# A change to a kernel

A Trainium2 kernel in raw Bass. Each change is traced through the code before it is run; then its result is given, and at the end why.

## The inputs

From the reference program:

~~~python
D_MODEL = 2048
BATCH = 1
SEQ = 256
DEPTH = 2
DEC_BATCH = 8
DEC_SEQ = 1
PAST_LEN = 2048
PAGE_SIZE = 128
N_EVEN = (DEPTH + 1) // 2
N_ODD = DEPTH // 2
HEAD_DIM = 128
H_A = D_MODEL // (2 * HEAD_DIM)
DK_A = HEAD_DIM
DV_A = HEAD_DIM
H_B = D_MODEL // (2 * HEAD_DIM)
DH_B = HEAD_DIM
MOBA_BLOCK = 256
MOBA_TOPK = 3
MOBA_QCHUNK = 16
ROT_DIM = DH_B // 4
ROPE_THETA = 500000.0
H_C = 8
DK_C = D_MODEL // H_C
DV_C = D_MODEL // H_C
RET_THETA = 10000.0
SCAN_CHUNK = 64
D_FF = 256 * ((8 * D_MODEL // 3 + 255) // 256)
CONV_W = 3
EPS = 1e-6
A_W = H_A * DK_A
B_W = H_B * DH_B
EVEN_IN = 4 * A_W + 3 * B_W
ODD_IN = 2 * H_C * DK_C + 2 * H_C * DV_C
PAGES_PER_BLOCK = MOBA_BLOCK // PAGE_SIZE
kernel_name = 'hgrn2_moba_retention_convffn_step'
_drawn_inputs = setup_inputs
def setup_inputs(seed: int = 0) -> dict:
    key = jax.random.key(seed)
    ks = jax.random.split(key, 24)
    f32 = jnp.float32
    n_pages = PAST_LEN // PAGE_SIZE
    used = DEC_BATCH * n_pages
    n_pool = used + max(1, used // 4)
    def nrm(k, shape, s):
        return jax.random.normal(k, shape, f32) * s
    perm = jax.random.permutation(ks[0], n_pool)
    page_table = perm[:used].reshape(DEC_BATCH, n_pages).astype(jnp.int32)
    return {
        'x_prompt': nrm(ks[1], (BATCH, SEQ, D_MODEL), 1.0),
        'x_sample': nrm(ks[2], (DEC_BATCH, DEC_SEQ, D_MODEL), 1.0),
        'cache_k': nrm(ks[3], (N_EVEN, n_pool, PAGE_SIZE, H_B, DH_B), 1.0),
        'cache_v': nrm(ks[4], (N_EVEN, n_pool, PAGE_SIZE, H_B, DH_B), 1.0),
        'page_table': page_table,
        'state_hgrn': nrm(ks[5], (N_EVEN, DEC_BATCH, H_A, DK_A, DV_A), 0.5),
        'state_ret': nrm(ks[6], (N_ODD, DEC_BATCH, H_C, DK_C, DV_C), 1.0),
        'state_conv': nrm(ks[7], (DEPTH, DEC_BATCH, CONV_W - 1, D_FF), 1.0),
        'norm_mix': 1.0 + nrm(ks[8], (DEPTH, D_MODEL), 0.05),
        'norm_ffn': 1.0 + nrm(ks[9], (DEPTH, D_MODEL), 0.05),
        'norm_final': 1.0 + nrm(ks[10], (D_MODEL,), 0.05),
        'w_in_even': nrm(ks[11], (N_EVEN, D_MODEL, EVEN_IN), D_MODEL ** -0.5),
        'w_out_even': nrm(ks[12], (N_EVEN, A_W + B_W, D_MODEL), (A_W + B_W) ** -0.5),
        'gn_hgrn': 1.0 + nrm(ks[13], (N_EVEN, A_W), 0.05),
        'lb_hgrn': nrm(ks[14], (N_EVEN, A_W), 0.5),
        'w_in_odd': nrm(ks[15], (N_ODD, D_MODEL, ODD_IN), D_MODEL ** -0.5),
        'w_out_odd': nrm(ks[16], (N_ODD, H_C * DV_C, D_MODEL), (H_C * DV_C) ** -0.5),
        'gn_ret': 1.0 + nrm(ks[17], (N_ODD, H_C * DV_C), 0.05),
        'w_ffn_in': nrm(ks[18], (DEPTH, D_MODEL, 2 * D_FF), D_MODEL ** -0.5),
        'conv_w': nrm(ks[19], (DEPTH, CONV_W, D_FF), CONV_W ** -0.5),
        'conv_b': nrm(ks[20], (DEPTH, D_FF), 0.01),
        'w_ffn_out': nrm(ks[21], (DEPTH, D_FF, D_MODEL), D_FF ** -0.5),
    }
def setup_inputs(seed=0):
    import zlib
    import numpy as np
    out = dict(_drawn_inputs(seed))
    spreads = {}
    factors = {'conv_b': 7.269}
    for name, (base, spread) in spreads.items():
        noise = np.random.default_rng([zlib.crc32(name.encode()), seed]).standard_normal(out[name].shape)
        drawn = base * np.exp(spread * noise) if base else spread * noise
        out[name] = jnp.asarray(drawn.astype(out[name].dtype))
    for name, factor in factors.items():
        out[name] = (out[name] * factor).astype(out[name].dtype)
    return out
~~~

## The kernel

This version passes the check below. Parts that the changes do not touch are left out, as marked.

~~~python
from contextlib import ExitStack
import numpy as np
import concourse.bass as bass
from concourse import mybir
F32 = mybir.dt.float32
F32R = mybir.dt.float32r
I32 = mybir.dt.int32
ALU = mybir.AluOpType
ACT = mybir.ActivationFunctionType
AX_X = mybir.AxisListType.X
P = 128
SEQ, DEC = 256, 8
TOK = SEQ + DEC
# ... lines 14 to 16 left out
HEADS = 8
# ... lines 18 to 39 left out
Z_QB, Z_KB, Z_VB, Z_QA, Z_FA, Z_IA, Z_GA = (HEADS * n for n in range(7))
ZE = 7 * HEADS
# ... lines 42 to 44 left out
class Steps:
    def __init__(self, sem, names):
        self.sem, self.names, self.K = sem, list(names), len(names)
        self.index = {n: k + 1 for k, n in enumerate(self.names)}
        assert len(self.index) == self.K
        self.next = 0
    def start(self, engine):
        engine.sem_inc(self.sem, 1)
    def one(self, name):
        assert self.names[self.next % self.K] == name, (self.names[self.next % self.K], name)
        self.next += 1
        return 1
    def at(self, name, turn=0):
        return turn * self.K + (1 + self.index[name])
    def before(self, turn):
        return turn * self.K + 1
class Phase:
    def __init__(self, kind, weights, first, tiles, ktu, src, t0):
        self.kind, self.w, self.first, self.n, self.ktu, self.src, self.t0 = kind, weights, first, tiles, ktu, src, t0
# ... lines 64 to 66 left out
def hybrid_step(nc, x_in, vecs, conv_state, w_even_in, w_even_out, w_odd_in, w_odd_out, w_f0_in, w_f0_o0, w_f0_o1,
# ... lines 68 to 71 left out
    with ctx:
        def sb(name, shape, dt=F32, stack=ctx):
            return stack.enter_context(nc.sbuf_tensor(name, shape, dt))
        def sem(name):
            return ctx.enter_context(nc.semaphore(name))
# ... lines 77 to 114 left out
        with ExitStack() as part:
            def se(name, shape, dt=F32):
                return sb(name, shape, dt, part)
            ze = se("ze", [P, ZE, TOK])
# ... lines 119 to 122 left out
            ropeb = se("ropeb", [32, 2, TOK])
            rt = se("rt", [32, 2, TOK])
            perm = se("perm", [32, 32])
# ... lines 126 to 216 left out
        def add(kind, w, first, tiles, ktu, src):
            phases.append(Phase(kind, w, first, tiles, ktu, src, phases[-1].end() if phases else 0))
            return phases[-1]
        E_IN = add("z_even", w_even_in, 0, ZE, 4, hA)
# ... lines 221 to 246 left out
        NV = Steps(sem("norm_vector"), ["lo", "sum"])
        NA = Steps(sem("norm_scalar"), ["square", "hi"])
        IV = Steps(sem("root_vector"), ["var", "n1", "n2", "rstd"])
        IA = Steps(sem("root_scalar"), ["ln", "rough"])
        FV = Steps(sem("ffn_vector"), ["a_prompt", "c1", "c2", "c3", "u_prompt", "u_sample", "hid_lo"])
        FA = Steps(sem("ffn_scalar"), ["history", "new_p", "new_s", "silu", "hid_hi"])
        y_ready, y_stored = sem("y_ready"), sem("y_stored")
        ab_cleared = sem("ab_cleared")
# ... lines 255 to 260 stand in the diff
        k_used, s_saved = sem("k_used"), sem("s_saved")
        kv_stored = sem("kv_stored")
        BV = Steps(sem("attn_vector"), ["masked", "max0", "max1", "negmax", "recip", "p0", "p1", "o_lo"])
        BA = Steps(sem("attn_scalar"), ["exp0", "exp1", "v_rows", "pT", "o_hi"])
        BP = Steps(sem("attn_tensor"), ["scores", "v_turned", "p_turned", "o"])
        GV = Steps(sem("hgrn_gates_vector"),
                   ["ls", "mxf", "cum", "c", "dk"] + [f"d{l}{s}" for l in range(LEVELS) for s in "lr"] + ["qe"])
        GA = Steps(sem("hgrn_gates_scalar"), ["abs", "exp", "ln", "ka", "fg", "dke", "levels"])
        gates_squashed = sem("gates_squashed")
        HV = Steps(sem("hgrn_vector"),
                   ["qdec", "vm", "qm"] + [f"{w}{c}" for c in range(2) for w in ("pra", "prb", "fold_a", "fold_b", "att")] + [ "s1", "s2", "s3", "s4"] + [f"sn{b}" for b in range(DEC)] + ["var", "n1", "n2", "rstd", "og", "gated", "o_lo"])
        HA = Steps(sem("hgrn_scalar"),
                   ["v_rows", "k_rows", "kv8", "ebl", "eb", "so8", "o_p", "o_s", "square", "lnv", "rough", "o_hi"])
        HP = Steps(sem("hgrn_tensor"),
# ... lines 275 to 278 left out
        SV = Steps(sem("sel_vector"), SVn)
        SA = Steps(sem("sel_scalar"), ["own", "G", "exp", "oexp"])
        SP_ = Steps(sem("sel_tensor"), ["own", "gates", "mxT", "mxb", "den"])
# ... lines 282 to 284 left out
        TV = Steps(sem("tail_vector"), ["pv", "sum", "lo"])
        TA = Steps(sem("tail_scalar"), ["hi"])
        QV = Steps(sem("ret_vector"),
# ... lines 288 to 290 left out
        QA = Steps(sem("ret_scalar"), ["silu", "v_rows", "kv0", "kv1", "kv2", "kv3", "o_p", "sfin", "ro0", "ro1", "ro2", "ro3", "o_s", "square", "lnv", "rough", "o_hi"])
        QP = Steps(sem("ret_tensor"), ["v_turned", "att", "k_turned", "t8", "o", "sfin", "kv0_0", "kv0_1", "kv0_2", "kv0_3",
# ... lines 293 to 295 left out
        XV, NFA = Steps(sem("final_sum"), ["sum"]), sem("final_square")
# ... lines 297 to 311 left out
        def _(sp):
# ... lines 313 to 315 left out
            def hgrn_states():
                sp.wait_ge(lo_done, 4 * ZE)
                for h in range(HEADS):
# ... lines 319 to 322 left out
                    sp.wait_ge(HV.sem, HV.at("s4", h))
# ... lines 324 to 337 left out
            def load_pair(p, i):
                for half in range(4):
                    n = p.ktu * P
                    row = i * 2 + (p.first + half // 2)
                    if not (isinstance(i, int) and p is phases[0] and i == 0):
                        row = row if isinstance(i, int) else sp.snap(row)
                        sp.wait_ge(lo_done, i * 8 + (p.u0 + 2 * half + 2 - SLOTS))
# ... lines 345 to 347 left out
                    sp.dma_start(raw[:, 2 * half:2 * half + 2, 0:n], src).then_inc(raw_landed[half], 16)
# ... lines 349 to 361 left out
        def _(pe):
            mm, tr = nc.tensor.matmul, nc.tensor.transpose
            for steps in (BP, HP, SP_, QP):
                steps.start(pe)
            def stream_tile(p, i, j, last_k=None):
                bank = st[j][:, 0:TOK]
                if not (isinstance(i, int) and p.t0 + 2 * i + j < 2):
                    pe.wait_ge(tile_free, 2 * i + (p.t0 + j - 1))
                for k in range(4):
                    pe.wait_ge(lo_done, 8 * i + (p.u0 + 4 * j + k + 1))
                    for q in range(p.ktu):
                        kt, c = k * p.ktu + q, slice(q * P, (q + 1) * P)
                        hi, lo = whi[:, 4 * j + k, c], wlo[:, 4 * j + k, c]
                        first, last = kt == 0, kt == 4 * p.ktu - 1
                        if p is E_IN and isinstance(i, int) and i == 0 and j == 0:
                            pe.wait_ge(first_lo, kt + 1)
                        if last_k is not None and last:
                            pe.wait_ge(NV.sem, NV.at("lo", MT * last_k - 1))
                        mm(bank, hi, p.src[0][:, kt, :], start=first, stop=False)
                        mm(bank, hi, p.src[1][:, kt, :], start=False, stop=False)
                        ins = mm(bank, lo, p.src[0][:, kt, :], start=False, stop=last)
                    ins.then_inc(unit_used, 1)
            def stream(p, a, b):
                with pe.Fori(a, b) as i:
                    for j in range(2):
                        stream_tile(p, i, j)
            def norm_sum(n):
                if n < 4:
                    pe.wait_ge(NV.sem, NV.before(MT * n))
                    pe.wait_ge(NA.sem, NA.before(MT * n))
                else:
                    pe.wait_ge(XV.sem, XV.before(MT))
                mm(m[5][:, 0:TOK], ones[:, :], acc[:, :], start=True, stop=True).then_inc(norm_summed, 1)
            def stream_under_norm(p, n):
                pe.wait_ge(NV.sem, NV.before(MT * n - 1))
                pe.wait_ge(NA.sem, NA.before(MT * n - 1))
                stream_tile(p, 0, 0, last_k=n)
# ... lines 399 to 411 stand in the diff
                q_, k_ = ze[:, Z_QB + h, :], ze[:, Z_KB + h, :]
                mm(st[1][:, 0:P], q_[:, 0:P], k_[:, 0:P], start=True, stop=False, skip_group_check=True)
                mm(st[1][:, P:384], q_[:, P:SEQ], k_[:, 0:SEQ], start=False, stop=True, skip_group_check=True)\
                    .then_inc(BP.sem, BP.one("scores"))
            def attention_values(h):
                pe.wait_ge(BV.sem, BV.at("masked", h))
                for c in range(2):
                    ins = tr(st[1][:, c * P:(c + 1) * P], ze[:, Z_VB + h, c * P:(c + 1) * P], ident[:, :])
                ins.then_inc(BP.sem, BP.one("v_turned"))
            def attention_weights(h):
                pe.wait_ge(BV.sem, BV.at("p1", h))
# ... lines 423 to 426 left out
            def attention_out(h):
                pe.wait_ge(BA.sem, BA.at("pT", h))
                mm(st[1][:, 0:SEQ], vtok[:, 0, :], pT[:, 0:SEQ], start=True, stop=False, skip_group_check=True)
                mm(st[1][:, P:SEQ], vtok[:, 1, :], pT[:, SEQ:384], start=False, stop=True, skip_group_check=True)\
                    .then_inc(BP.sem, BP.one("o"))
            def value_pages(b, first, last):
                if first == 0:
# ... lines 434 to 436 left out
                for g in range(first, last):
                    n = PAGES * b + g
                    pe.wait_ge(v_landed[n % VSLOTS], 16 * (n // VSLOTS + 1))
                    for j in range(4):
                        ins = mm(st[0][32 * j:32 * j + 8, 0:2 * P], Pb[:, g * HEADS:(g + 1) * HEADS], v_slot(n)[:, j * 2 * P:(j + 1) * 2 * P],
# ... lines 442 to 451 left out
            def hgrn_head(h):
# ... lines 453 to 464 left out
                tr(m[5][0:8, P:2 * P], ze[:, Z_IA + h, SEQ:TOK], ident[:, :]).then_inc(HP.sem, HP.one("t8"))
                pe.wait_ge(GV.sem, GV.before(h + 1))
# ... lines 467 to 476 left out
                pe.wait_ge(HV.sem, HV.at("att1", h))
# ... lines 478 to 507 left out
            def retention_stage(h, par, stage):
# ... lines 509 to 516 left out
                elif stage == 1:
                    pe.wait_ge(QV.sem, QV.at("kx2", h))
# ... lines 519 to 532 left out
                elif stage == 2:
                    pe.wait_ge(QV.sem, QV.at("att", h))
# ... lines 535 to 541 left out
                    pe.wait_ge(QV.sem, QV.at("k1", h))
# ... lines 543 to 547 left out
                    pe.wait_ge(QV.sem, QV.at("vm", h))
                    sample_updates(0, (1, 2, 5, 0))
                elif stage == 3:
                    pe.wait_ge(QV.sem, QV.at("s0_3", h))
# ... lines 552 to 554 left out
                elif stage == 4:
                    pe.wait_ge(QV.sem, QV.at("s1_3", h))
                    sample_out(1).then_inc(QP.sem, QP.one("so"))
                elif stage == 5:
                    pe.wait_ge(QA.sem, QA.at("ro3", h))
                    for e in range(2):
                        ins = mm(m[0][:, e * 8:(e + 1) * 8], ro4[:, e * P:(e + 1) * P], eye4[:, :], start=(e == 0), stop=(e == 1),
# ... lines 562 to 564 left out
                    for e in range(2):
                        ins = mm(m[1][:, 0:TOK], ones[:, :], roT[:, e, :], start=(e == 0), stop=(e == 1))
                    ins.then_inc(QP.sem, QP.one("ssum"))
                elif stage == 6:
                    pe.wait_ge(QA.sem, QA.at("square", h))
                    for e in range(2):
                        ins = mm(m[2][:, 0:TOK], ones[:, :], kr[:, e, :], start=(e == 0), stop=(e == 1))
                    ins.then_inc(QP.sem, QP.one("vsum"))
            def sample_updates(d, banks):
                for q in range(4):
                    r = slice(32 * q, 32 * q + 8)
                    mm(m[banks[q]][:, :], rkv[r, d * P:(d + 1) * P], rvm[r, :, :], start=True, stop=True, tile_position=(32 * q, 0))\
                        .then_inc(QP.sem, QP.one(f"kv{d}_{q}"))
            def sample_out(d):
                for b in range(DEC):
                    c = 32 * (b % 4)
                    ins = mm(m[3][c:c + 8, 0:RK], rqm[:, d, b, :], R0[:, d, b, :], start=(b < 4 and d == 0),
                             stop=(b >= 4 and d == 1), tile_position=(0, c))
                return ins
            pe.wait_ge(consts_set, 1)
            pe.wait_ge(const_landed, 16 * N_CONST)
            for j in range(2):
                stream_tile(E_IN, 0, j)
                if j == 0:
                    pe.wait_ge(first_squares, 4)
                    for t in range(MT):
# ... lines 591 to 622 stand in the diff
            mm(m[0][:, 0:64], ones[:, :], qk[:, :, :], start=True, stop=True).then_inc(SP_.sem, SP_.one("own"))
            Sv = S[:, :, :, :].rearrange("p b (j two) h -> p b j two h", two=2)
            for k in range(2):
                ins = mm(m[1][:, :], ones[:, :], Sv[:, :, :, k, :], start=(k == 0), stop=(k == 1))
            ins.then_inc(SP_.sem, SP_.one("gates"))
            pe.wait_ge(SV.sem, SV.at("tmax"))
            tr(m[2][0:64, 0:P], mxt[:, :, :].rearrange("p b h -> p (b h)"), ident[:, :]).then_inc(SP_.sem, SP_.one("mxT"))
            pe.wait_ge(SV.sem, SV.at("diag"))
            mm(m[3][:, 0:64], ones[0:64, :], dg[:, :], start=True, stop=True).then_inc(SP_.sem, SP_.one("mxb"))
            pe.wait_ge(SV.sem, SV.at("tsum"))
            mm(m[4][:, 0:64], ones[:, :], mxt[:, :, :], start=True, stop=True).then_inc(SP_.sem, SP_.one("den"))
# ... lines 634 to 636 left out
            pe.wait_ge(BV.sem, BV.before(HEADS))
            pe.wait_ge(BA.sem, BA.before(HEADS))
            pe.wait_ge(HV.sem, HV.before(HEADS))
            pe.wait_ge(HA.sem, HA.before(HEADS))
            pe.wait_ge(TV.sem, TV.before(1))
            pe.wait_ge(TA.sem, TA.before(1))
            stream(E_OUT, 0, MT // 2)
            for p in F0:
                if p.src is not hB:
                    pe.wait_ge(FV.sem, FV.before(p.need))
                if p is F0[0]:
                    stream_under_norm(p, 1)
                else:
                    stream(p, 0, p.n // 2)
            def project(h, s):
                stream_tile(O_IN, h * (ZH // 2) + s // 2, s % 2)
            pe.wait_ge(NV.sem, NV.before(MT * 2 - 1))
            pe.wait_ge(NA.sem, NA.before(MT * 2 - 1))
            stream_tile(O_IN, 0, 0, last_k=2)
# ... lines 656 to 670 left out
            pe.wait_ge(QV.sem, QV.before(HEADS))
            pe.wait_ge(QA.sem, QA.before(HEADS))
            stream(O_OUT, 0, MT // 2)
            for p in F1:
                if p.src is not hB:
                    pe.wait_ge(FV.sem, FV.before(p.need))
# ... lines 677 to 682 left out
        def _(act):
# ... lines 684 to 688 left out
            def hi_tile(p, i, j):
                for k in range(4):
                    if k % 2 == 0:
                        act.wait_ge(raw_landed[2 * j + k // 2], 16 * i + 16 * (p.u0 // 8 + 1))
                    if not (isinstance(i, int) and p.u0 + 8 * i == 0):
                        act.wait_ge(unit_used, 8 * i + (p.u0 + 4 * j + k + 1 - SLOTS))
                    n = p.ktu * P
                    A(whi[:, 4 * j + k, 0:n], raw[:, 4 * j + k, 0:n], ACT.Copy).then_inc(hi_done, 1)
# ... lines 697 to 705 left out
            def evac(p, i, j):
                t = 2 * i + j
                if p.kind.startswith("out_"):
                    n, g = p.norm
                    act.wait_ge(tile_free, t + (p.t0 + 1))
                    if p.kind == "out_final":
                        act.wait_ge(XV.sem, XV.before(t))
                        A(sq[:, :], tile(x, t), ACT.Square).then_inc(NFA, 1)
                    else:
                        norm_tile(n, t, g, hB if p.kind == "out_norm_hB" else hA)
                elif p.kind.startswith("ffn") and j == 0:
                    pair = i + p.pair0
                    act.wait_ge(FV.sem, FV.before(pair + FT * p.layer))
                    A(ab_s[:, :, 0:2], tile(cst, pair, 0, 2 * DEC).rearrange("p (b c) -> p b c", c=2), ACT.Copy)\
                        .then_inc(FA.sem, FA.one("history"))
                elif p.kind.startswith("ffn"):
                    pair = i + p.pair0
                    turn = pair + FT * p.layer
                    act.wait_ge(tile_free, 2 * i + (p.t0 + 1))
                    act.wait_ge(FA.sem, FA.at("history", turn))
                    A(tile(cout, pair, 0, PAD), ab[:, SEQ:SEQ + PAD], ACT.Copy).then_inc(FA.sem, FA.one("new_p"))
                    A(tile(cout, pair, PAD, PAD + 2 * DEC).rearrange("p (b c) -> p b c", c=2), ab_s[:, :, 1:3], ACT.Copy)\
                        .then_inc(FA.sem, FA.one("new_s"))
                    act.wait_ge(FV.sem, FV.at("c3", turn))
                    A(sil[:, :], cv1[:, :], ACT.Silu).then_inc(FA.sem, FA.one("silu"))
                    act.wait_ge(FV.sem, FV.at("u_sample", turn))
                    A(tile(hid1[0] if p.kind == "ffn_hid1" else hA[0], i), ug[:, :], ACT.Copy).then_inc(FA.sem, FA.one("hid_hi"))
# ... lines 733 to 737 left out
            def turn_over(p, nxt):
                for j in range(2):
                    if nxt is not None:
                        hi_tile(nxt, 0, j)
                    evac(p, p.n // 2 - 1, j)
# ... lines 743 to 817 left out
            def load_decay(h):
                act.dma_start(dmat[:, :], c_decay[bass.ds(h, 1), :, :].rearrange("o p n -> p (o n)")).then_inc(dm_landed, 16)
            def retention_stage(h, par, stage, more=True):
                z = ZH * par
                if stage == 0:
                    act.wait_ge(QV.sem, QV.before(h))
# ... lines 824 to 832 left out
                elif stage == 2:
                    if more:
                        act.wait_ge(QV.sem, QV.at("att", h))
# ... lines 836 to 851 left out
                elif stage == 5:
                    act.wait_ge(QP.sem, QP.at("so_turned", h))
                    A(roT[:, :, SEQ:TOK], m[0][:, 0:16].rearrange("p (e t) -> p e t", e=2), ACT.Copy).then_inc(QA.sem, QA.one("o_s"))
                    act.wait_ge(QV.sem, QV.at("oc", h))
                    A(kr[:, :, :], roT[:, :, :], ACT.Square).then_inc(QA.sem, QA.one("square"))
                elif stage == 6:
                    act.wait_ge(QV.sem, QV.at("var", h))
# ... lines 859 to 864 left out
                elif stage == 7:
                    act.wait_ge(r_sf_stored, 16 * h + 16)
                    act.wait_ge(QV.sem, QV.at("gated", h))
                    A(mixed[0][:, bass.ds(h * 2, 2), :], qr[:, :, :], ACT.Copy).then_inc(QA.sem, QA.one("o_hi"))
            act.wait_ge(vec_landed, 16)
            for c in range(4):
# ... lines 871 to 873 left out
                if c == 0:
                    hi_tile(E_IN, 0, 0)
            for c in range(4):
                A(ze[:, 4 * c:4 * c + 4, :], x[:, 4 * c:4 * c + 4, :], ACT.Square).then_inc(first_squares, 1)
            hi_tile(E_IN, 0, 1)
            rough_root(0)
            act.wait_ge(const_landed, 16 * N_CONST)
            def pick_query(b):
                act.wait_ge(q_spread, b)
                A(qm8[:, :], qt8[:, :], ACT.Copy, scale=eye8[:, bass.ds(b, 1)]).then_inc(q_picked, 1)
            def copy_query(b):
                act.wait_ge(q_spread, b + 1)
                act.wait_ge(k_used, PAGES * b)
# ... lines 887 to 893 stand in the diff
            for k in range(2):
                ins = A(qt8[:, k * 512:(k + 1) * 512], m[4 + k][0:8, :], ACT.Copy)
            ins.then_inc(q8_saved, 1)
            act.wait_ge(q8_saved, 1)
            pick_query(0)
            copy_query(0)
            with act.Fori(0, 7) as b:
# ... lines 901 to 911 stand in the diff
            nc.scalar.preload_act_table_set("natural_log_exp_and_others")
            act.wait_ge(unit_used, 4 * ZE)
            act.wait_ge(k_used, PAGES * DEC)
            act.wait_ge(gates_squashed, 2)
            act.wait_ge(SP_.sem, SP_.at("own"))
            A(own[:, :, :], m[0][:, 0:64].rearrange("p (h b) -> p b h", h=HEADS), ACT.Copy).then_inc(SA.sem, SA.one("own"))
            act.wait_ge(SP_.sem, SP_.at("gates"))
# ... lines 919 to 929 left out
            act.wait_ge(TV.sem, TV.at("sum"))
# ... lines 931 to 933 left out
            for j in range(2):
                hi_tile(E_OUT, 0, j)
            body(E_OUT)
            turn_over(E_OUT, F0[0])
            rough_root(1)
            for a, b in zip(F0, F0[1:] + [O_IN]):
# ... lines 940 to 942 left out
                turn_over(a, b)
# ... lines 944 to 947 left out
            def project(h, s):
                if isinstance(h, int) and h == HEADS - 1 and s >= ZH - 2:
                    hi_tile(O_OUT, 0, s % 2)
                else:
                    hi_tile(O_IN, h * (ZH // 2) + (s // 2 + 1), s % 2)
# ... lines 953 to 965 left out
            act.wait_ge(QV.sem, QV.before(HEADS))
# ... lines 967 to 969 left out
            turn_over(O_OUT, F1[0])
            rough_root(3)
            for a, b in zip(F1, F1[1:] + [None]):
                if a is F1[0]:
                    act.wait_ge(cst_landed, 32)
                body(a)
                turn_over(a, b)
            rough_root(4)
# ... lines 978 to 984 stand in the diff
                    dve.wait_ge(hi_done, 8 * i + (p.u0 + 4 * j + k + 1))
                    n = p.ktu * P
                    v.tensor_tensor(wlo[:, 4 * j + k, 0:n], raw[:, 4 * j + k, 0:n], whi[:, 4 * j + k, 0:n].bitcast(F32),
                                    ALU.subtract).then_inc(lo_done, 1)
            def clear_sum(n):
                dve.wait_ge(norm_summed, n)
                v.memset(acc[:, :], 0.0).then_inc(acc_cleared, 1)
            def norm_tile(n, t, g, dst):
                dve.wait_ge(NA.sem, t * 2 + NA.at("hi", MT * (n - 1)))
                v.scalar_tensor_tensor(out=tile(dst[1], t), in0=tile(x, t), scalar=col(t + g),
                                       in1=tile(dst[0], t).bitcast(F32), op0=ALU.mult, op1=ALU.subtract)\
                    .then_inc(NV.sem, NV.one("lo"))
                dve.wait_ge(NA.sem, t * 2 + NA.at("square", MT * (n - 1)))
                dve.wait_ge(NV.sem, t * 2 + NV.at("lo", MT * (n - 1)))
                v.tensor_tensor(acc[:, :], acc[:, :], sq[:, :], ALU.add).then_inc(NV.sem, NV.one("sum"))
            def norm_factor(n):
                dve.wait_ge(norm_summed, n + 1)
                v.tensor_scalar(var[:, :], m[5][:, 0:TOK], 1.0 / D_MODEL, EPS, ALU.mult, ALU.add).then_inc(IV.sem, IV.one("var"))
            def refine(root, square, a, b, count, steps, turn):
                v.scalar_tensor_tensor(out=a, in0=square, scalar=-0.5, in1=root, op0=ALU.mult, op1=ALU.mult)\
                    .then_inc(count.sem, count.one(steps[0]))
                dve.wait_ge(count.sem, count.at(steps[0], turn))
                v.tensor_tensor(b, a, root, ALU.mult).then_inc(count.sem, count.one(steps[1]))
                dve.wait_ge(count.sem, count.at(steps[1], turn))
                v.scalar_tensor_tensor(out=root, in0=b, scalar=1.5, in1=root, op0=ALU.add, op1=ALU.mult)\
                    .then_inc(count.sem, count.one(steps[2]))
            def norm_root(n):
                dve.wait_ge(IA.sem, IA.at("rough", n))
                refine(rstd[:, :], var[:, :], sq[:, :], root_tmp[:, :], IV, ("n1", "n2", "rstd"), n)
                dve.wait_ge(IV.sem, IV.at("rstd", n))
            def evac(p, i, j):
# ... lines 1016 to 1019 left out
                if p.kind.startswith("z_"):
                    v.tensor_tensor(tile(ze if p.kind == "z_even" else zo, t), bank[:, 0:TOK], rstd[:, :], ALU.mult)\
                        .then_inc(tile_free, 1)
                elif p.kind.startswith("out"):
                    v.tensor_tensor(tile(x, t), bank[:, 0:TOK], tile(x, t), ALU.add).then_inc(tile_free, 1)
                    if p.kind == "out_final":
                        dve.wait_ge(NFA, t + 1)
                        dve.wait_ge(XV.sem, XV.before(t))
                        v.tensor_tensor(acc[:, :], acc[:, :], sq[:, :], ALU.add).then_inc(XV.sem, XV.one("sum"))
# ... lines 1029 to 1032 left out
                elif j == 0:
# ... lines 1034 to 1037 left out
                    v.tensor_tensor(ab[:, PAD:PAD + SEQ], bank[:, 0:SEQ], rstd[:, 0:SEQ], ALU.mult)\
                        .then_inc(FV.sem, FV.one("a_prompt"))
# ... lines 1040 to 1042 left out
                    v.tensor_scalar(cv1[:, :], ab[:, 0:CONV_OUT], col(pair + w), col(pair + (w + 3 * FT)), ALU.mult, ALU.add)\
                        .then_inc(FV.sem, FV.one("c1"))
                    dve.wait_ge(FV.sem, FV.at("c1", turn))
                    v.scalar_tensor_tensor(out=cv2[:, :], in0=ab[:, 1:1 + CONV_OUT], scalar=col(pair + (w + FT)), in1=cv1[:, :],
                                           op0=ALU.mult, op1=ALU.add).then_inc(FV.sem, FV.one("c2"))
                    dve.wait_ge(FV.sem, FV.at("c2", turn))
                    v.scalar_tensor_tensor(out=cv1[:, :], in0=ab[:, 2:2 + CONV_OUT], scalar=col(pair + (w + 2 * FT)), in1=cv2[:, :],
                                           op0=ALU.mult, op1=ALU.add).then_inc(FV.sem, FV.one("c3"))
                else:
# ... lines 1052 to 1057 left out
                    v.tensor_tensor(ug[:, 0:SEQ], sil[:, 0:SEQ], bt[:, 0:SEQ], ALU.mult).then_inc(FV.sem, FV.one("u_prompt"))
                    v.tensor_tensor(ug[:, SEQ:TOK], sil[:, PAD + SEQ:CONV_OUT:3], bt[:, SEQ:TOK], ALU.mult)\
                        .then_inc(FV.sem, FV.one("u_sample"))
                    dst = hid1 if p.kind == "ffn_hid1" else hA
                    dve.wait_ge(FA.sem, FA.at("hid_hi", turn))
                    v.tensor_tensor(tile(dst[1], i), ug[:, :], tile(dst[0], i).bitcast(F32), ALU.subtract)\
                        .then_inc(FV.sem, FV.one("hid_lo"))
# ... lines 1065 to 1070 left out
            def body(p):
                with dve.Fori(0, p.n // 2 - 1) as i:
                    for j in range(2):
                        lo_tile(p, i + 1, j)
                        evac(p, i, j)
            def turn_over(p, nxt):
                for j in range(2):
# ... lines 1078 to 1094 stand in the diff
                    kk = kring[:, g % 4, h * P:(h + 1) * P]
                    ins = v.tensor_tensor_reduce(kk, kk, qbc[:, h * P:(h + 1) * P], 1.0, 0.0, ALU.mult, ALU.add,
                                                 Sb[:, g, h:h + 1])
                ins.then_inc(k_used, 1)
            def save_scores(b):
                dve.wait_ge(k_used, PAGES * (b + 1))
                v.tensor_copy(S[:, bass.ds(b, 1), :, :].rearrange("p o g h -> p (o g h)"),
                              Sb[:, :, :].rearrange("p g h -> p (g h)")).then_inc(s_saved, 1)
                dve.wait_ge(s_saved, b + 1)
            def attention_softmax(h):
                dve.wait_ge(BP.sem, BP.at("scores", h))
                v.tensor_tensor(sm[:, :], st[1][:, 0:384], cau[:, :], ALU.add).then_inc(BV.sem, BV.one("masked"))
                dve.wait_ge(BV.sem, BV.at("masked", h))
                for k, (a, b) in enumerate(((0, P), (P, 384))):
                    v.tensor_reduce(mx2[:, k:k + 1], sm[:, a:b], AX_X, ALU.max).then_inc(BV.sem, BV.one(f"max{k}"))
                dve.wait_ge(BV.sem, BV.at("max1", h))
                v.tensor_scalar(nmx[:, :], mx2[:, :], -(P ** -0.5), None, ALU.mult).then_inc(BV.sem, BV.one("negmax"))
            def attention_scale(h):
                dve.wait_ge(BA.sem, BA.at("exp1", h))
                v.reciprocal(rl[:, :], lsum[:, :]).then_inc(BV.sem, BV.one("recip"))
                dve.wait_ge(BV.sem, BV.at("recip", h))
                for k, (a, b) in enumerate(((0, P), (P, 384))):
                    v.tensor_scalar(sm[:, a:b], sm[:, a:b], rl[:, k:k + 1], None, ALU.mult).then_inc(BV.sem, BV.one(f"p{k}"))
            def attention_out(h):
                dve.wait_ge(BA.sem, BA.at("o_hi", h))
                v.tensor_tensor(hA[1][:, HEADS + h, 0:SEQ], st[1][:, 0:SEQ], hA[0][:, HEADS + h, 0:SEQ].bitcast(F32),
                                ALU.subtract).then_inc(BV.sem, BV.one("o_lo"))
            def hgrn_gates(h, piece):
                par = h % 2
                f = ze[:, Z_FA + h, :]
                if piece == 0:
                    dve.wait_ge(GA.sem, GA.at("ln", h))
                    v.scalar_tensor_tensor(out=lsg[:, :], in0=f, scalar=0.0, in1=g1[:, :], op0=ALU.min, op1=ALU.subtract)\
                        .then_inc(GV.sem, GV.one("ls"))
                    v.scalar_tensor_tensor(out=g2[:, :], in0=f, scalar=0.0, in1=g1[:, :], op0=ALU.max, op1=ALU.add)\
                        .then_inc(GV.sem, GV.one("mxf"))
                elif piece == 1:
                    dve.wait_ge(GV.sem, GV.at("mxf", h))
                    v.tensor_tensor_scan(bcum[par][:, :], reset[:, :], lsg[:, 0:SEQ], 0.0, ALU.mult, ALU.add).then_inc(GV.sem, GV.one("cum"))
                    dve.wait_ge(GV.sem, GV.at("cum", h))
                    v.tensor_tensor(cdec[:, :], bcum[par][:, :], g2[:, 0:SEQ], ALU.add).then_inc(GV.sem, GV.one("c"))
                elif piece == 2:
                    dve.wait_ge(GV.sem, GV.at("c", h))
                    bl = bcum[par][:, :].rearrange("p (c n) -> p c n", n=CHUNK)[:, :, CHUNK - 1:CHUNK]
                    v.tensor_tensor(kd[par][:, :].rearrange("p (c n) -> p c n", n=CHUNK), bl.to_broadcast([P, NCH, CHUNK]),
                                    cdec[:, :].rearrange("p (c n) -> p c n", n=CHUNK), ALU.subtract).then_inc(GV.sem, GV.one("dk"))
                    for l in range(LEVELS):
# ... lines 1142 to 1146 left out
                        v.tensor_tensor(ev[:, :, 0:B], ref, cv[:, :, 0:B], ALU.subtract).then_inc(GV.sem, GV.one(f"d{l}l"))
                        v.tensor_tensor(ev[:, :, B:2 * B], bv[:, :, B:2 * B], ref, ALU.subtract).then_inc(GV.sem, GV.one(f"d{l}r"))
                else:
                    dve.wait_ge(GA.sem, GA.at("levels", h))
                    q_ = ze[:, Z_QA + h:Z_QA + h + 1, 0:SEQ].to_broadcast([P, LEVELS, SEQ])
                    v.tensor_tensor(QE[:, :, :], EL[:, :, :], q_, ALU.mult).then_inc(GV.sem, GV.one("qe"))
            def hgrn_head(h):
                par, more = h % 2, h + 1 < HEADS
                dve.wait_ge(HA.sem, HA.at("eb", h))
                v.tensor_tensor(qdec[:, :], ebt[:, :], ze[:, Z_QA + h, 0:SEQ], ALU.mult).then_inc(HV.sem, HV.one("qdec"))
                v.tensor_tensor(vm8[:, :, :], kv8[:, None, P:2 * P].to_broadcast([8, 8, P]), eye8[:, :, None].to_broadcast([8, 8, P]),
                                ALU.mult).then_inc(HV.sem, HV.one("vm"))
                v.tensor_tensor(qm[:, :, :], ze[:, Z_QA + h:Z_QA + h + 1, SEQ:TOK].to_broadcast([P, 8, 8]), eye[:, :, :], ALU.mult)\
                    .then_inc(HV.sem, HV.one("qm"))
                for c, (b0, b1) in enumerate(((m[0], m[1]), (m[3], m[4]))):
                    dve.wait_ge(HP.sem, HP.at(f"lev{c}", h))
                    if c:
                        dve.wait_ge(HV.sem, HV.at("att0", h))
                    v.tensor_tensor(pr[:, 0:4, :], b0[:, :].rearrange("p (l t) -> p l t", l=4), levm[:, 0:4, :], ALU.mult)\
                        .then_inc(HV.sem, HV.one(f"pra{c}"))
                    v.tensor_tensor(pr[:, 4:7, :], b1[:, 0:384].rearrange("p (l t) -> p l t", l=3), levm[:, 4:7, :], ALU.mult)\
                        .then_inc(HV.sem, HV.one(f"prb{c}"))
# ... lines 1169 to 1274 left out
            def retention_stage(h, par, stage):
                z = ZH * par
                if stage == 0:
                    for w, first, dst, s in (("q", z + Z_Q, qr, 1.0), ("k", z + Z_K, kr, RK ** -0.5)):
                        x1, x2 = zo[:, first, :], zo[:, first + 1, :]
                        if w == "q":
                            dve.wait_ge(QA.sem, QA.before(h))
                            dve.wait_ge(QP.sem, QP.before(h))
                            dve.wait_ge(QV.sem, QV.before(h))
                            dve.wait_ge(tile_free, ZH * h + (O_IN.t0 + ZH))
                        else:
                            dve.wait_ge(QV.sem, QV.at("qx2", h))
                        for a, b, o, op, n in ((x1, x2, 0, ALU.subtract, ("a", "b", "x1")), (x2, x1, 1, ALU.add, ("c", "d", "x2"))):
                            if o:
                                dve.wait_ge(QV.sem, QV.at(w + "x1", h))
                            v.scalar_tensor_tensor(out=r1[:, :], in0=a, scalar=s, in1=ropec[:, 0, :], op0=ALU.mult, op1=ALU.mult)\
                                .then_inc(QV.sem, QV.one(w + n[0]))
                            v.scalar_tensor_tensor(out=r2[:, :], in0=b, scalar=s, in1=ropec[:, 1, :], op0=ALU.mult, op1=ALU.mult)\
                                .then_inc(QV.sem, QV.one(w + n[1]))
                            dve.wait_ge(QV.sem, QV.at(w + n[1], h))
                            v.tensor_tensor(dst[:, o, :], r1[:, :], r2[:, :], op).then_inc(QV.sem, QV.one(w + n[2]))
                elif stage == 1:
                    dve.wait_ge(QP.sem, QP.at("att", h))
                    dve.wait_ge(dm_landed, 16 * h + 16)
                    v.tensor_tensor(aT[:, :], m[0][:, 0:384], dmat[:, :], ALU.mult).then_inc(QV.sem, QV.one("att"))
                    dve.wait_ge(QP.sem, QP.at("k_turned", h))
                    for s in range(2):
                        v.tensor_scalar(rk_[:, s, :], m[2][:, s * RK:(s + 1) * RK],
                                        sdec[:, bass.ds(h, 1), s:s + 1].rearrange("p o n -> p (o n)"), None, ALU.mult)\
                            .then_inc(QV.sem, QV.one(f"k{s}"))
                    for d in range(2):
                        ins = v.tensor_tensor(rqm[:, d, :, :], qr[:, d:d + 1, SEQ:TOK].to_broadcast([P, 8, 8]), reye[:, :, :], ALU.mult)
                    ins.then_inc(QV.sem, QV.one("qm"))
                    dve.wait_ge(QA.sem, QA.at("kv3", h))
                    v.tensor_tensor(rvm[:, :, :], rkv[:, None, RK:2 * RK].to_broadcast([P, 2, RK]),
                                    pairs[:, :, None].to_broadcast([P, 2, RK]), ALU.mult).then_inc(QV.sem, QV.one("vm"))
                elif stage in (2, 3):
                    dve.wait_ge(r_s0_landed, 32 * h + 32)
                    d = stage - 2
                    for q, bank in enumerate(((1, 2, 5, 0), (1, 2, 5, 4))[d]):
                        dve.wait_ge(QP.sem, QP.at(f"kv{d}_{q}", h))
                        v.scalar_tensor_tensor(out=R0[:, d, 2 * q:2 * q + 2, :], in0=R0[:, d, 2 * q:2 * q + 2, :],
                                               scalar=gam[:, bass.ds(h, 1)], in1=m[bank][:, :].rearrange("p (b e) -> p b e", b=2),
                                               op0=ALU.mult, op1=ALU.add).then_inc(QV.sem, QV.one(f"s{d}_{q}"))
                elif stage == 5:
                    dve.wait_ge(QP.sem, QP.at("ssum", h))
                    v.tensor_scalar(r1[:, :], m[1][:, 0:TOK], 1.0 / RK, None, ALU.mult).then_inc(QV.sem, QV.one("mean"))
                    dve.wait_ge(QV.sem, QV.at("mean", h))
                    v.tensor_tensor(roT[:, :, :], roT[:, :, :], r1[:, None, :].to_broadcast([P, 2, TOK]), ALU.subtract)\
                        .then_inc(QV.sem, QV.one("oc"))
                elif stage == 6:
                    dve.wait_ge(QP.sem, QP.at("vsum", h))
                    v.tensor_scalar(r2[:, :], m[2][:, 0:TOK], 1.0 / RK, EPS, ALU.mult, ALU.add).then_inc(QV.sem, QV.one("var"))
                    dve.wait_ge(QA.sem, QA.at("rough", h))
                    refine(qr[:, 0, :], r2[:, :], r1[:, :], qr[:, 1, :], QV, ("n1", "n2", "rstd"), h)
                elif stage == 7:
                    dve.wait_ge(QV.sem, QV.at("rstd", h))
# ... lines 1332 to 1334 left out
                    ins.then_inc(QV.sem, QV.one("og"))
                    dve.wait_ge(QV.sem, QV.at("og", h))
                    v.tensor_tensor(qr[:, :, :], roT[:, :, :], gate[:, :, :], ALU.mult).then_inc(QV.sem, QV.one("gated"))
                    dve.wait_ge(QA.sem, QA.at("o_hi", h))
                    v.tensor_tensor(mixed[1][:, bass.ds(h * 2, 2), :], qr[:, :, :], mixed[0][:, bass.ds(h * 2, 2), :].bitcast(F32),
                                    ALU.subtract).then_inc(QV.sem, QV.one("o_lo"))
            v.memset(ones[:, :], 1.0).then_inc(consts_set, 1)
            for t in range(MT):
# ... lines 1343 to 1345 left out
                if t == 3:
                    lo_tile(E_IN, 0, 0)
            lo_tile(E_IN, 0, 1)
            norm_factor(0)
            norm_root(0)
            with dve.Fori(0, 4) as i:
                for j in range(2):
                    lo_tile(E_IN, i + 1, j)
# ... lines 1354 to 1381 stand in the diff
            v.tensor_copy(vs[:, :, :], ze[:, Z_VB:Z_VB + HEADS, SEQ:TOK]).then_inc(SV.sem, SV.one("vs"))
            dve.wait_ge(SV.sem, SV.at("vs"))
            dve.wait_ge(unit_used, 4 * ZE)
            dve.wait_ge(hc_landed, 48)
            dve.wait_ge(gates_squashed, 2)
            select_blocks()
            dve.wait_ge(SV.sem, SV.before(1))
# ... lines 1389 to 1391 left out
            dve.wait_ge(HV.sem, HV.before(HEADS))
# ... lines 1393 to 1396 left out
            v.tensor_tensor(oS2[:, :, :], po[:, :, :].rearrange("p b h -> p h b"), vs[:, :, :], ALU.mult)\
                .then_inc(TV.sem, TV.one("pv"))
            dve.wait_ge(v_saved, DEC)
            dve.wait_ge(TV.sem, TV.at("pv"))
            v.tensor_tensor(oS2[:, :, :], oS2[:, :, :], oS[:, :, :], ALU.add).then_inc(TV.sem, TV.one("sum"))
            dve.wait_ge(TA.sem, TA.at("hi"))
            v.tensor_tensor(hA[1][:, HEADS:MT, SEQ:TOK], oS2[:, :, :], hA[0][:, HEADS:MT, SEQ:TOK].bitcast(F32), ALU.subtract)\
                .then_inc(TV.sem, TV.one("lo"))
            dve.wait_ge(kv_stored, 32)
            start_phase(E_OUT)
            for j in range(2):
                lo_tile(E_OUT, 0, j)
            body(E_OUT)
            turn_over(E_OUT, F0[0])
# ... lines 1411 to 1447 left out
            dve.wait_ge(QV.sem, QV.before(HEADS))
# ... lines 1449 to 1523 left out
def _constants():
# ... lines 1525 to 1532 left out
    perm = np.zeros((32, 32), f)
# ... lines 1534 to 1618 left out
~~~

## The check

Each version is built for the chip and then run in the instruction-level simulator with its race detector on. The run must end, and the outputs must be finite and agree with the reference within bounds. A version can fail by a data race, a semaphore race, a deadlock, NaN or inf, wrong values, a read of memory that it has not written, or a refusal by the build. The simulator fills memory that was never written with NaN and refuses most reads of bytes that still belong to an earlier tile.

## Change 1, to the kernel above

~~~diff
--- before.py
+++ after.py
@@ -255,6 +255,8 @@
         cst_landed, cout_stored = sem("cst_landed"), sem("cout_stored")
         RP = sem("rope_swapped")
         RV = Steps(sem("rope_vector"), ["cos", "sin", "add"])
+        sample_swapped = sem("sample_swapped")
+        UV = Steps(sem("sample_rope_vector"), ["cos", "sin", "add"])
         q8_turned, q8_saved, q_picked, q_spread, q_copied = sem("q8_turned"), sem("q8_saved"), sem("q_picked"), sem("q_spread"), sem("q_copied")
         pt_landed = sem("pt_landed")
         k_landed = [sem(f"k_landed{n}") for n in range(4)]
@@ -399,13 +401,15 @@
                 norm_sum(n)
                 stream_tile(p, 0, 1)
                 stream(p, 1, p.n // 2)
-            def rope(first, turn0):
+            def swap_samples():
+                mm(m[0][0:32, 0:HEADS * DEC], perm[:, :], ze[0:32, Z_QB:Z_QB + HEADS, SEQ:TOK], start=True, stop=True).then_inc(sample_swapped, 1)
+            def rope(first, turn0, cols):
                 for half in range(2):
                     for t in range(4):
                         n = turn0 + 4 * half + t
-                        if half:
+                        if n >= 4:
                             pe.wait_ge(RV.sem, RV.at("sin", n - 4))
-                        mm(m[t][0:32, 0:TOK], perm[:, :], ze[0:32, first + 4 * half + t, :], start=True, stop=True).then_inc(RP, 1)
+                        mm(m[t][0:32, 0:cols], perm[:, :], ze[0:32, first + 4 * half + t, 0:cols], start=True, stop=True).then_inc(RP, 1)
             def attention_scores(h):
                 pe.wait_ge(BV.sem, BV.before(h))
                 pe.wait_ge(BA.sem, BA.before(h))
@@ -591,32 +595,35 @@
                         ins = mm(m[5][:, 0:TOK], ones[:, :], ze[:, t, :], start=(t == 0), stop=(t == MT - 1))
                     ins.then_inc(norm_summed, 1)
             stream(E_IN, 1, 4)
+            stream_tile(E_IN, 4, 0)
             pe.wait_ge(tile_free, HEADS)
-            rope(Z_QB, 0)
-            pe.wait_ge(RV.sem, RV.before(HEADS))
+            swap_samples()
+            stream_tile(E_IN, 4, 1)
+            pe.wait_ge(UV.sem, UV.at("add"))
             for h in range(HEADS):
                 ins = tr(m[4 + h // 4][0:8, (h % 4) * P:(h % 4 + 1) * P], ze[:, Z_QB + h, SEQ:TOK], ident[:, :])
             ins.then_inc(q8_turned, 1)
+            stream_tile(E_IN, 5, 0)
             def spread_query():
                 for k in range(2):
                     ins = mm(m[4 + k][:, :], ones[0:8, :], qm8[:, k * 512:(k + 1) * 512], start=True, stop=True)
                 ins.then_inc(q_spread, 1)
             pe.wait_ge(q_picked, 1)
             spread_query()
-            for j in range(2):
-                stream_tile(E_IN, 4, j)
+            stream_tile(E_IN, 5, 1)
             with pe.Fori(0, 7) as b:
                 for c in range(3):
                     for j in range(2):
-                        stream_tile(E_IN, b * 3 + (5 + c), j)
+                        stream_tile(E_IN, b * 3 + (6 + c), j)
                     if c == 1:
                         pe.wait_ge(q_picked, b + 2)
                         pe.wait_ge(q_copied, b + 1)
                         spread_query()
-            stream(E_IN, 26, 28)
+            stream(E_IN, 27, 28)
+            rope(Z_QB, 0, SEQ)
             pe.wait_ge(tile_free, ZE)
             pe.wait_ge(q_copied, DEC)
-            rope(Z_KB, HEADS)
+            rope(Z_KB, HEADS, TOK)
             pe.wait_ge(RV.sem, RV.before(2 * HEADS))
             pe.wait_ge(s_saved, DEC)
             pe.wait_ge(SV.sem, SV.at("qk"))
@@ -887,7 +894,7 @@
                 for k in range(2):
                     ins = A(qbc[:, k * 512:(k + 1) * 512], m[4 + k][:, :], ACT.Copy)
                 ins.then_inc(q_copied, 1)
-            for i in range(1, 5):
+            for i in range(1, 6):
                 for j in range(2):
                     hi_tile(E_IN, i, j)
             act.wait_ge(q8_turned, 1)
@@ -901,11 +908,10 @@
                 pick_query(b + 1)
                 for c in range(3):
                     for j in range(2):
-                        hi_tile(E_IN, b * 3 + (5 + c), j)
+                        hi_tile(E_IN, b * 3 + (6 + c), j)
                 copy_query(b + 1)
-            for i in (26, 27):
-                for j in range(2):
-                    hi_tile(E_IN, i, j)
+            for j in range(2):
+                hi_tile(E_IN, 27, j)
             act.wait_ge(tile_free, ZE)
             A(ze[:, Z_IA:Z_IA + HEADS, :], ze[:, Z_IA:Z_IA + HEADS, :], ACT.Silu).then_inc(gates_squashed, 1)
             A(ze[:, Z_GA:Z_GA + HEADS, :], ze[:, Z_GA:Z_GA + HEADS, :], ACT.Sigmoid).then_inc(gates_squashed, 1)
@@ -978,7 +984,7 @@
         @block.vector
         def _(dve):
             v = nc.vector
-            for steps in (NV, FV, RV, BV, GV, HV, SV, TV, QV, IV, XV):
+            for steps in (NV, FV, RV, UV, BV, GV, HV, SV, TV, QV, IV, XV):
                 steps.start(dve)
             def lo_tile(p, i, j):
                 for k in range(4):
@@ -1078,17 +1084,27 @@
                     if nxt is not None:
                         lo_tile(nxt, 0, j)
                     evac(p, p.n // 2 - 1, j)
-            def rope(first, turn0):
+            def sample_rope():
+                z_ = ze[0:32, Z_QB:Z_QB + HEADS, SEQ:TOK]
+                r0, r1_ = (rt[:, k, 0:HEADS * DEC].rearrange("p (h b) -> p h b", h=HEADS) for k in range(2))
+                c_, s_ = (ropeb[:, k:k + 1, SEQ:TOK].to_broadcast([32, HEADS, DEC]) for k in range(2))
+                dve.wait_ge(sample_swapped, 1)
+                v.tensor_tensor(r0, z_, c_, ALU.mult).then_inc(UV.sem, UV.one("cos"))
+                v.tensor_tensor(r1_, m[0][0:32, 0:HEADS * DEC].rearrange("p (h b) -> p h b", h=HEADS), s_, ALU.mult).then_inc(UV.sem, UV.one("sin"))
+                dve.wait_ge(UV.sem, UV.at("sin"))
+                v.tensor_tensor(z_, r0, r1_, ALU.add).then_inc(UV.sem, UV.one("add"))
+                dve.wait_ge(UV.sem, UV.at("add"))
+            def rope(first, turn0, cols):
                 with dve.Fori(0, 2) as half:
                     for t in range(4):
                         n = half * 4 + (turn0 + t)
-                        z_ = ze[0:32, bass.ds(half * 4 + (first + t), 1), :].rearrange("p o n -> p (o n)")
+                        z_ = ze[0:32, bass.ds(half * 4 + (first + t), 1), 0:cols].rearrange("p o n -> p (o n)")
                         dve.wait_ge(RP, n + 1)
                         dve.wait_ge(RV.sem, RV.before(n))
-                        v.tensor_tensor(rt[:, 0, :], z_, ropeb[:, 0, :], ALU.mult).then_inc(RV.sem, RV.one("cos"))
-                        v.tensor_tensor(rt[:, 1, :], m[t][0:32, 0:TOK], ropeb[:, 1, :], ALU.mult).then_inc(RV.sem, RV.one("sin"))
+                        v.tensor_tensor(rt[:, 0, 0:cols], z_, ropeb[:, 0, 0:cols], ALU.mult).then_inc(RV.sem, RV.one("cos"))
+                        v.tensor_tensor(rt[:, 1, 0:cols], m[t][0:32, 0:cols], ropeb[:, 1, 0:cols], ALU.mult).then_inc(RV.sem, RV.one("sin"))
                         dve.wait_ge(RV.sem, RV.at("sin", n))
-                        v.tensor_tensor(z_, rt[:, 0, :], rt[:, 1, :], ALU.add).then_inc(RV.sem, RV.one("add"))
+                        v.tensor_tensor(z_, rt[:, 0, 0:cols], rt[:, 1, 0:cols], ALU.add).then_inc(RV.sem, RV.one("add"))
             def score_page(b, g):
                 dve.wait_ge(k_landed[g % 4], 64 * b + 16 * (g // 4 + 1))
                 for h in range(HEADS):
@@ -1354,28 +1370,36 @@
                     evac(E_IN, i, j)
             dve.wait_ge(const_landed, 16 * N_CONST)
             dve.wait_ge(tile_free, HEADS)
-            rope(Z_QB, 0)
+            lo_tile(E_IN, 5, 0)
+            sample_rope()
+            evac(E_IN, 4, 0)
+            lo_tile(E_IN, 5, 1)
+            evac(E_IN, 4, 1)
             share = (3, 3, 3, 3, 2, 2)
             with dve.Fori(0, 7) as b:
                 g = 0
                 dve.wait_ge(q_copied, b + 1)
                 for n, k in enumerate(share):
-                    lo_tile(E_IN, b * 3 + (5 + n // 2), n % 2)
-                    evac(E_IN, b * 3 + (4 + n // 2), n % 2)
+                    lo_tile(E_IN, b * 3 + (6 + n // 2), n % 2)
+                    evac(E_IN, b * 3 + (5 + n // 2), n % 2)
                     for _ in range(k):
                         score_page(b, g)
                         g += 1
                 save_scores(b)
             dve.wait_ge(q_copied, DEC)
-            for n in range(4):
-                lo_tile(E_IN, 26 + n // 2, n % 2)
-                evac(E_IN, 25 + n // 2, n % 2)
-                for g in range(4 * n, 4 * n + 4):
+            for n in range(2):
+                lo_tile(E_IN, 27, n)
+                evac(E_IN, 26, n)
+                for g in range(5 * n, 5 * n + 5):
                     score_page(DEC - 1, g)
-            turn_over(E_IN, None)
+            for n in range(2):
+                for g in range(10 + 3 * n, 13 + 3 * n):
+                    score_page(DEC - 1, g)
+                evac(E_IN, 27, n)
             save_scores(DEC - 1)
+            rope(Z_QB, 0, SEQ)
             dve.wait_ge(tile_free, ZE)
-            rope(Z_KB, HEADS)
+            rope(Z_KB, HEADS, TOK)
             dve.wait_ge(RV.sem, RV.before(2 * HEADS))
             v.tensor_tensor(qk[:, :, :], ze[:, Z_QB:Z_QB + HEADS, SEQ:TOK], ze[:, Z_KB:Z_KB + HEADS, SEQ:TOK], ALU.mult)\
                 .then_inc(SV.sem, SV.one("qk"))
~~~

### Trace

1. Inventory, in diff order.
- Declarations: new semaphore `sample_swapped`; new counter `UV` (cos, sin, add).
- PE helpers: `swap_samples` writes `m[0][0:32, 0:64]`; `rope` gets `cols`, and its wait condition becomes `n >= 4`.
- PE stream: tiles (4,0), (4,1), (5,0), (5,1) are placed around swap, transpose and first spread; the loop index shifts from 5 to 6; tail is `stream(E_IN, 27, 28)`, then the prompt rope of Q.
- ACT: leading `hi_tile` range ends at 5, loop offset 6, tail only 27.
- DVE: `UV` started, `sample_rope` added, `rope` takes `cols`, loop offsets 6/5, tail pages redistributed, Q rope moved after `save_scores`.

2. New counter values. `steps.start(dve)` brings UV to 1. The three operations take it to 2, 3, 4. `UV.at("sin")` = 1+2 = 3, `UV.at("add")` = 1+3 = 4. Only DVE increments it. `sample_swapped` is incremented once, by the matmul itself, and waited for at 1. Both match.

3. Operands of the swap. The matmul takes `perm` [32,32] and `ze[0:32, Z_QB:Z_QB+HEADS, SEQ:TOK]`: 8 heads × 8 samples = 64 columns into 64 fp32 columns, 256 bytes, one bank. Stationary and moving both start at partition 0. PE has already waited for `const_landed` and for `tile_free >= 8`, so tiles 0..7 are written. Legal and ordered.

4. Operands of `sample_rope`. Column order of `m[0]` is (h, b), as is the `"p (h b) -> p h b"` view. The cosine row `ropeb[:, k:k+1, SEQ:TOK]` is broadcast over heads, giving [32,8,8] indexed by b; the old code used the same row for every head. Only one input of "sin" is in PSUM. `rt` has TOK = 264 columns, so 64 fit. Arithmetic is equal to the old sample part.

5. Are its hazards closed? z_ is read by PE before being overwritten: `dve.wait_ge(sample_swapped, 1)` precedes. The product reads of r0 and r1_ follow `UV.at("sin")`; cos was issued before sin on VectorE, whose queue is strict FIFO according to the Trainium skill's PSUM page, and sin's completion is after cos's in that queue. Since DRAIN alone does not make a read-after-write safe, the explicit wait matters, and it is there. The final wait at `UV.at("add")` covers later reuse of `rt`.

6. First trips of the handshake: can it deadlock?
- DVE's first loop ends with `lo_tile(4,1)` and `evac(3,1)`, tile_free = 8, lo_done = 40.
- PE (4,0) needs tile_free 2·4−1 = 7 and lo_done 33..36: available. It uses units to 36.
- ACT `hi_tile(5,0)`, with eight slots, needs unit_used 33..36: satisfied. DVE `lo_tile(5,0)` follows.
- PE swaps; DVE sample_rope proceeds without needing (4,1). PE (4,1) needs tile_free 8: available. ACT `hi_tile(5,1)` needs units 37..40: satisfied.
- DVE `evac(4,0)` gives 9, `lo_tile(5,1)` follows, `evac(4,1)` gives 10.
- PE waits UV 4, transposes, then (5,0) needs tile_free 9. ACT gets `q8_turned`, picks query 0. PE spreads. (5,1) needs tile_free 10.
No cycle: ACT reaches `q8_turned` only after `hi_tile(5,1)`, whose supplier (4,1) stands before the transposes on PE.

7. Banks 4 and 5. `m[5]` held the norm sum. Its read `norm_factor(0)` is older on DVE than the UV add that PE waits for. ACT reads both banks for `qt8`, with `q8_saved` waited before `pick_query(0)`; PE's spread waits `q_picked`. Closed.

8. Loop b=0: ACT copies query 0 after q_spread 1, so `q_copied` is 1 and DVE enters. DVE `lo_tile(6,0)` needs ACT's hi, which needs PE (5,0): done. `evac(5,0)` gives tile_free 11, exactly 2·6−1 for PE (6,0). After (7,1), PE waits q_picked 2 (ACT picked before its hi tiles) and q_copied 1. ACT `copy_query(1)` waits k_used 16, the sum of 3+3+3+3+2+2. For b=3, tiles are 15..17 for lo and 14..16 for evac. For b=6, lo reaches 26 and evac 25, tile_free = 52, and PE (26,1) needs 52. `q_picked` 8 comes from `pick_query(7)` with q_spread 7.

9. Tail. DVE waits q_copied 8; ACT's `copy_query(7)` waits k_used 112, already issued. ACT then does `hi_tile(27)`. DVE lo(27,0), evac(26,0) gives 53, which PE (27,0) needs; evac(26,1) gives 54 for (27,1). Pages: 0–4, 5–9, 10–12, 13–15 = 16. Both final evacuations bring tile_free to 56 = ZE. `save_scores(7)` waits k_used 128. Counts close.

10. Late prompt rope. PE n=0..3 writes banks 0..3 with no RV wait. Bank 0's earlier reader was sample_rope, covered by UV 4; banks 1..3 have no printed earlier use. n=4..7 wait for sin of 0..3. The removed `RV.before(HEADS)` guarded K turns 8..11; is the bank now free? n=8 waits `RV.at("sin", 4)` = 4·3+3 = 15, the read of bank 0 in turn 4. Likewise 9..11. The `n >= 4` condition closes it.

11. Its addresses: Q rope now touches columns 0:256 only, so the samples are not rotated twice. K rope still covers TOK. The width slice, with a length-one head dimension, collapses to a 2-D pattern with unit step. RP reaches 16 in all, RV 49, so `RV.before(16)` = 49 still holds for scores and `qk`. The `qk` samples of Q are covered by the earlier UV wait. Transposes read columns 256:264, disjoint from this later write.

12. Do readers of prompt Q run earlier now? Printed attention scores stand after PE's `RV.before(2 * HEADS)`. ACT's Silu and Sigmoid touch IA and GA tiles only. No early reader is printed.

13. Unprinted: the order in which SP and GpSimd issue weight pairs and K pages. `load_pair` for pair 5 waits only for lo_done of pair 4, which suits the shift. If weights and pages shared one queue with fixed interleaving, the shift by one pair could matter; those lines are left out and the verdict does not rest on them.

14. Weighing: every printed counter, bank and tile agrees after the shift. The riskiest new access is the unguarded-looking write of `m[0]` in the later Q rope after the sample swap, closed by `pe.wait_ge(UV.sem, UV.at("add"))`; the K reuse is closed by `if n >= 4`. The forecast is a pass, with residual doubt on the hidden load queues.

Verdict before the run: it passes the check (chance of passing: 88 in 100).

### Result

The version passed the check.

## Why change 1 passed

A near version deadlocked:

~~~text
DeadlockException: Deadlock detected!
simulate(): machine quiescent with 24 timeline(s) still parked — deadlock:
  core 0 I-10876: parked on SemWait { wait: SyncWait { sync_type: semaphore, id: 134, ant_name: Some("sample_rope_vector"), wait_mode: sem_ge_imm, wait_value: Some(3), wait_reg: None }, receive_overhead_ns: 7 }
  core 0 I-1254: parked on SemWait { wait: SyncWait { sync_type: semaphore, id: 134, ant_name: Some("sample_rope_vector"), wait_mode: sem_ge_imm, wait_value: Some(4), wait_reg: None }, receive_overhead_ns: 29 }
[cut]
~~~

From that version to this one:

~~~diff
--- before.py
+++ after.py
@@ -985,5 +985,5 @@
         def _(dve):
             v = nc.vector
-            for steps in (NV, FV, RV, BV, GV, HV, SV, TV, QV, IV, XV):
+            for steps in (NV, FV, RV, UV, BV, GV, HV, SV, TV, QV, IV, XV):
                 steps.start(dve)
             def lo_tile(p, i, j):
~~~

The easiest place to break is the new counter `UV`. `Steps.at` returns `turn * self.K + (1 + self.index[name])`, so every target includes one increment that no named step makes; `steps.start(engine)` makes it. With `UV` in DVE's start tuple, the counter is 1, then cos, sin and add take it to 2, 3 and 4. That meets `UV.at("sin")` = 3 and `UV.at("add")` = 4.

The near version differs only in that tuple. Without the start, cos and sin bring the counter to 2. The message shows one instruction parked on `sample_rope_vector` at 3 and another at 4. The only wait for 3 is DVE's wait before the add. DVE's own wait for 4 comes after it, so the second is PE's wait before the query transposes. The add stands behind the first wait and is never issued, so the counter stays at 2 and neither can be met. This rule comes from the kernel's own code.

The moved work also holds. PE can turn the queries only after the sample rotation, and the later Q rope writes `m[0]` only after `pe.wait_ge(UV.sem, UV.at("add"))`. That rope covers columns 0:256, so the samples are rotated once. `if n >= 4` replaces the removed `RV.before(HEADS)` wait: turn 8 waits for 15, the sin of turn 4 on the same bank.

The trace in hindsight. The forecast was right. Step 2 decided it: it recounts the start to 1 and the steps to 2, 3, 4, where the near version stops at 2. Steps 6 to 10 close the shifted pipeline and the bank reuse; their counts recompute. Step 6 takes eight slots for `SLOTS`, whose definition is left out; the printed index `4 * j + k` supports it. Step 5 leans on queue order for the cos result; the Trainium skill's VectorE page also reports that one intervening DVE op removed the stale read. Step 13's doubt about the hidden load queues is settled by the pass for the simulator only; a chip run is not run.

To carry over. When a change adds a counter whose targets include a start increment, check that exactly one engine's start list names it, then recount the first wait from that value.
